# Decoder layers with memory attention, latent attention, convolution and gated feed-forward blocks

A Trainium2 kernel in raw Bass, and a series of changes to it. Each change is traced through the code, then its result is given.

The kernel carries 512 token columns in `XT` through three mixers with memory attention and four gated feed-forward blocks, with RMS norms between them. Weights arrive by DMA in units of eight 128 by 128 tiles in the `RAW` buffers, and the scalar and vector engines split each unit into a high part `WH` and a low part `WL`, so that `dense` issues three matmuls per tile into rotating PSUM banks. Each engine has a `Queue` of instructions and waits that is filled in Python and played in a block at the end; a token is a semaphore with the count that a signalled instruction reaches. `Ring` buffers and `bank_free` store the tokens that the next user must wait for, and `Queue.wait` drops a wait whose count that queue has already waited for. Generators held in `tasks` let `head_norm`, `to_rows` and similar work issue their second half at a later `tick()`.

## The inputs

The reference program's inputs, by name, type and shape:

~~~text
x: float32 [1, 512, 1024]
mem: float32 [1, 256, 1024]
positions: int32 [1, 512]
norm_mix: float32 [2, 1024]
norm_ffn: float32 [2, 1024]
w_out: float32 [2, 1024, 1024]
mem_norm: float32 [1024]
w_mem_kv: float32 [1024, 512]
mem_q_gain: float32 [2, 64]
mem_k_gain: float32 [2, 64]
fox_w_in: float32 [1, 1024, 2572]
fox_b_f: float32 [1, 12]
fox_q_gain: float32 [1, 64]
fox_k_gain: float32 [1, 64]
mla_w_in: float32 [1, 1024, 672]
mla_qa_norm: float32 [1, 256]
mla_kva_norm: float32 [1, 128]
mla_w_q_up: float32 [1, 256, 1152]
mla_w_kv_up: float32 [1, 128, 1536]
mla_q_gain: float32 [1, 96]
mla_k_gain: float32 [1, 96]
moba_w_in: float32 [0, 1024, 2560]
moba_q_gain: float32 [0, 64]
moba_k_gain: float32 [0, 64]
ffn_w_up: float32 [2, 1024, 5632]
ffn_conv_w: float32 [2, 3, 5632]
ffn_conv_b: float32 [2, 5632]
ffn_w_down: float32 [2, 2816, 1024]
mem_2: float32 [1, 256, 1024]
positions_2: int32 [1, 512]
g_ffn1_2: float32 [1, 1024]
w_ffn1_gate_2: float32 [1, 1024, 2816]
w_ffn1_up_2: float32 [1, 1024, 2816]
w_ffn1_down_2: float32 [1, 2816, 1024]
g_mix_2: float32 [1, 1024]
w_in_2: float32 [1, 1024, 1536]
g_q_2: float32 [1, 64]
g_k_2: float32 [1, 64]
sinks_2: float32 [1, 8]
w_dw_2: float32 [1, 31, 256]
b_dw_2: float32 [1, 256]
g_conv_ln_2: float32 [1, 256]
b_conv_ln_2: float32 [1, 256]
g_mem_2: float32 [1, 1024]
w_mem_kv_2: float32 [1, 1024, 512]
g_mq_2: float32 [1, 64]
g_mk_2: float32 [1, 64]
w_out_2: float32 [1, 1024, 1024]
g_ffn2_2: float32 [1, 1024]
w_ffn2_gate_2: float32 [1, 1024, 2816]
w_ffn2_up_2: float32 [1, 1024, 2816]
w_ffn2_down_2: float32 [1, 2816, 1024]
~~~

## The kernel

This version passes the check below. Parts that the changes do not touch are left out, as marked.

~~~python
from contextlib import ExitStack
import numpy as np
from concourse import mybir
F32 = mybir.dt.float32
F32R = mybir.dt.float32r
BF16 = mybir.dt.bfloat16
I32 = mybir.dt.int32
ALU = mybir.AluOpType
ACT = mybir.ActivationFunctionType
AX = mybir.AxisListType.X
T = 512
MEM = 256
D = 1024
KC = D // 128
FF = 2816
FC = FF // 128
HALF = FC // 2
EPS = 1e-6
NEG = -1.0e30
UT = 8
NRAW = 4
NSPL = 2
AHEAD = 1
TABLES = "natural_log_exp_and_others"
PI = float(np.pi)
C1 = 6.28125
C2 = float(np.float32(int((2 * np.pi - C1) * 2 ** 20) / 2 ** 20))
C3 = float(2 * np.pi - C1 - C2)
def weight_plan():
    t = []
    def out(name, layer, col, rows=8, row0=0):
        for k in range(rows):
            t.append((name, layer, row0 + 128 * k, col))
    def ffn(gate, up, down, layer, off):
        for s in range(2):
            for p in range(HALF):
                c = 128 * (HALF * s + p)
                out(gate, layer, c)
                out(up, layer, off + c)
            for c in range(8):
                out(down, layer, 128 * c, HALF, 128 * HALF * s)
    for name in ("w_mem_kv", "w_mem_kv_2"):
        for c in range(4):
            out(name, 0, 128 * c)
    for c in range(21):
        out("fox", 0, 128 * c)
    for c in range(8):
        out("w_out", 0, 128 * c)
    ffn("ffn_w_up", "ffn_w_up", "ffn_w_down", 0, FF)
    for c in range(6):
        out("mla", 0, 128 * c)
    for c in range(9):
        out("mla_q", 0, 128 * c, 2)
    for c in range(12):
        out("mla_kv", 0, 128 * c, 1)
    for c in range(8):
        out("w_out", 1, 128 * c)
    ffn("ffn_w_up", "ffn_w_up", "ffn_w_down", 1, FF)
    ffn("w_ffn1_gate_2", "w_ffn1_up_2", "w_ffn1_down_2", 0, 0)
    for c in range(12):
        out("w_in_2", 0, 128 * c)
    for c in range(8):
        out("w_out_2", 0, 128 * c)
    ffn("w_ffn2_gate_2", "w_ffn2_up_2", "w_ffn2_down_2", 0, 0)
    return t
PARAMS = [("mix0", 8), ("mix1", 8), ("nf0", 8), ("nf1", 8), ("memn", 8), ("f1", 8), ("mix2", 8), ("memn2", 8),
# ... lines 67 to 70 left out
def param_plan():
    at, n = {}, 0
    for name, k in PARAMS:
        at[name] = n
        n += k
    return at, n
class Queue:
    def __init__(self, sem):
        self.sem, self.ops, self.n, self.seen = sem, [], 0, {}
    def __call__(self, fn, *after, signal=True):
        self.wait(*after)
        self.ops.append((fn, self.sem if signal else None))
        if signal:
            self.n += 1
        return (self.sem, self.n) if signal else None
    def wait(self, *after):
        for a in after:
            if isinstance(a, list):
                self.wait(*a)
            elif a is not None and self.seen.get(a[0], 0) < a[1]:
                self.seen[a[0]] = a[1]
                self.ops.append((None, a))
    def play(self, eng):
        for fn, what in self.ops:
            if fn is None:
                eng.wait_ge(*what)
            else:
                ins = fn(eng)
                if what is not None:
                    ins.then_inc(what, 1)
class Ring:
    def __init__(self, items):
        self.items, self.free, self.at = items, [[] for _ in items], -1
    def take(self):
        self.at = (self.at + 1) % len(self.items)
        return self.at, self.items[self.at], self.free[self.at]
def program(nc, io):
    with ExitStack() as ctx:
        def sb(name, shape, dt=F32):
            return ctx.enter_context(nc.sbuf_tensor(name, shape, dt))
        def sem(name):
            return ctx.enter_context(nc.semaphore(name))
        PA, NPAR = param_plan()
        plan = weight_plan()
        n_units = (len(plan) + UT - 1) // UT
        pe, dve, act, pool_q, sp = (Queue(sem(n)) for n in ("s_pe", "s_dve", "s_act", "s_pool", "s_sp"))
        s_raw = [sem(f"s_raw{i}") for i in range(NRAW)]
        def pool(fn, *after):
            return pool_q(fn, (pool_q.sem, pool_q.n) if pool_q.n else None, *after)
        def dma(dst, src, s, count, *after):
            sp.wait(*after)
            sp.ops.append((lambda e: e.dma_start(dst, src).then_inc(s, 16), None))
            return (s, count)
        XT = sb("XT", [128, KC, T])
        HNh = sb("HNh", [128, KC, T], F32R)
        HNl = sb("HNl", [128, KC, T], F32R)
        RAW = [sb(f"RAW{i}", [128, 128 * UT]) for i in range(NRAW)]
        WH = [sb(f"WH{i}", [128, 128 * UT], F32R) for i in range(NSPL)]
        WL = [sb(f"WL{i}", [128, 128 * UT], F32R) for i in range(NSPL)]
        PAR = sb("PAR", [128, NPAR])
        CONST = sb("CONST", [128, 640])
        IDENT, ONES, BLK, PM, PB = (CONST[:, 128 * i:128 * i + 128] for i in range(5))
        CB = sb("CB", [128, 384], BF16)
        IDB, MCAUS, MPREV = (CB[:, 128 * i:128 * i + 128] for i in range(3))
        CR = sb("CR", [128, 256], F32R)
        ONESR, BLKR = CR[:, 0:128], CR[:, 128:256]
        sq_parts = Ring([(sb(f"SQH{i}", [128, T], F32R), sb(f"SQL{i}", [128, T], F32R)) for i in range(2)])
        ACC = sb("ACC", [128, T])
        acc_free = [[]]
        EPSC = sb("EPSC", [128, 2])
        ROPE = sb("ROPE", [128, 4, T])
        KMEM = sb("KMEM", [128, 3, 2, MEM])
        VMEM = sb("VMEM", [128, 2, 2, MEM])
        STAT = sb("STAT", [128, 2, 4, 16])
        NSINK = sb("NSINK", [128, 8])
        rs = Ring([sb(f"RS{i}", [128, T]) for i in range(2)])
        sq = Ring([sb(f"SQ{i}", [128, T]) for i in range(2)])
        tmp = Ring([sb(f"TMP{i}", [128, T]) for i in range(3)])
        base = nc.sbuf_base
        mixer = ExitStack()
        def mb(name, shape, dt=F32, stack=mixer):
            return stack.enter_context(nc.sbuf_tensor(name, shape, dt))
        QA = mb("QA", [128, 12, T])
        KA = mb("KA", [128, 12, T])
        VA = mb("VA", [128, 4, 768])
        MQ = mb("MQ", [128, 2, T])
        pp = Ring([mb(f"PP{i}", [128, T]) for i in range(3)])
        pt = Ring([mb(f"PT{i}", [128, T]) for i in range(2)])
        OT = mb("OT", [128, D])
        mixer.close()
        ffn_mem = ExitStack()
        Gh = mb("Gh", [128, HALF, T], F32R, ffn_mem)
        Gl = mb("Gl", [128, HALF, T], F32R, ffn_mem)
        cv = Ring([mb(f"CV{i}", [128, T], F32, ffn_mem) for i in range(4)])
        gf = Ring([mb(f"GF{i}", [128, T], F32, ffn_mem) for i in range(2)])
        ffn_mem.close()
        PS = [ctx.enter_context(nc.psum_tensor(f"PS{i}", [128, T], F32)) for i in range(8)]
        bank_free = [[] for _ in range(8)]
        def par(name, i=0, rows=slice(0, 128), n=1):
            a = PA[name] + i
            return PAR[rows, a:a + n]
        s_par, s_const, s_cb, s_pos, s_x, s_mem = (sem(n) for n in ("s_par", "s_const", "s_cb", "s_pos", "s_x", "s_mem"))
        s_cum, s_out = sem("s_cum"), sem("s_out")
        class Weights:
            def __init__(self):
                self.at = 0
                self.raw_free = {}
                self.used = {}
                self.loaded = -1
                self.ready = {}
            def load_to(self, u):
                while self.loaded < min(u, n_units - 1):
                    self.loaded += 1
                    v = self.loaded
                    dma(RAW[v % NRAW][:, :], io["w"][v], s_raw[v % NRAW], 16 * (v // NRAW + 1),
                        self.raw_free.get(v - NRAW))
            def prepare(self, u):
                if u >= n_units or u in self.ready:
                    return
                r, h, l = RAW[u % NRAW], WH[u % NSPL], WL[u % NSPL]
                landed = (s_raw[u % NRAW], 16 * (u // NRAW + 1))
                a = act(lambda e: e.activation(h[:, :], r[:, :], ACT.Copy), landed, self.used.get(u - NSPL))
                b = dve(lambda e: e.tensor_tensor(l[:, :], r[:, :], h[:, :], ALU.subtract), landed, a,
                        self.used.get(u - NSPL))
                self.raw_free[u] = [a, b]
                self.ready[u] = [a, b]
                self.load_to(u + NRAW)
            def tile(self, key):
                assert plan[self.at] == key, (plan[self.at], key)
                u, j = divmod(self.at, UT)
                if j == 0:
                    for v in range(u, u + AHEAD + 1):
                        self.prepare(v)
                self.at += 1
                last = j == UT - 1 or self.at == len(plan)
                c = slice(128 * j, 128 * j + 128)
                return WH[u % NSPL][:, c], WL[u % NSPL][:, c], self.ready[u], (u if last else None)
        W = Weights()
        tasks = []
        def tick():
            for t in list(tasks):
                try:
                    next(t)
                except StopIteration:
                    tasks.remove(t)
        def start(t):
            tasks.append(t)
        def flush():
            while tasks:
                tick()
        dense_at = [0]
        def dense(name, layer, col, rhs, N=T, row0=0, banks=(0, 1, 2, 3, 4)):
            b = banks[dense_at[0] % len(banks)]
            dense_at[0] += 1
            pe.wait(bank_free[b])
            n = len(rhs)
            for k, (xh, xl, got) in enumerate(rhs):
                wh, wl, ready, last = W.tile((name, layer, row0 + 128 * k, col))
                out = PS[b][:, 0:N]
                pe(lambda e, o=out, a=wh, x=xh, k=k: e.matmul(o, a, x, start=(k == 0), stop=False),
                   ready, got, signal=False)
                pe(lambda e, o=out, a=wh, x=xl: e.matmul(o, a, x, start=False, stop=False), signal=False)
                t = pe(lambda e, o=out, a=wl, x=xh, k=k: e.matmul(o, a, x, start=False, stop=(k == n - 1)),
                       signal=(last is not None or k == n - 1))
                if last is not None:
                    W.used[last] = t
            return b, t
        def split(src, h, l, *after):
            a = act(lambda e: e.activation(h, src, ACT.Copy), *after)
            b = dve(lambda e: e.tensor_tensor(l, src, h, ALU.subtract), a, *after)
            return [a, b]
        def rsqrt(bank, rows, N, scale, done):
            j, R, free = rs.take()
            a = act(lambda e: e.activation(R[rows, 0:N], PS[bank][rows, 0:N], ACT.Ln, bias=EPSC[rows, 0:1],
                                           scale=scale), done, free, t_eps)
            bank_free[bank] = [a]
            a = act(lambda e: e.activation(R[rows, 0:N], R[rows, 0:N], ACT.Exp, scale=-0.5), a)
            return j, R, a
        aux = [0]
        def aux_bank():
            aux[0] += 1
            return 5 + aux[0] % 2
        class ColumnNorm:
            def __init__(self, X, gain, N=T, at=0):
                self.X, self.gain, self.N, self.at0, self.n = X, gain, N, at, 0
                self.fed = []
            def feed(self, c, token):
                N = self.N
                j, S, free = sq.take()
                a = act(lambda e: e.activation(S[:, 0:N], self.X[:, c, 0:N], ACT.Square), token, free)
                self.fed.append(token)
                first, last = self.n == 0, self.n == KC - 1
                self.n += 1
                if first:
                    self.sum = dve(lambda e: e.tensor_copy(ACC[:, 0:N], S[:, 0:N]), a, acc_free[0])
                else:
                    self.sum = dve(lambda e: e.tensor_tensor(ACC[:, 0:N], ACC[:, 0:N], S[:, 0:N], ALU.add), a, self.sum)
                sq.free[j] = [self.sum]
                if last:
                    self.token = pe(lambda e: e.matmul(PS[7][:, 0:N], ONES, ACC[:, 0:N], start=True, stop=True),
                                    self.sum, t_const, bank_free[7])
                    acc_free[0] = [self.token]
            def finish(self, hn_free):
                N, o = self.N, self.at0
                j, R, a = rsqrt(7, slice(0, 128), N, 1.0 / D, self.token)
                out = []
                for c in range(KC):
                    i, B, free = tmp.take()
                    g = dve(lambda e, B=B, c=c: e.scalar_tensor_tensor(
                        B[:, 0:N], self.X[:, c, 0:N], par(self.gain, c), R[:, 0:N], ALU.mult, ALU.mult),
                        a, self.fed, free, t_par)
                    h, l = HNh[:, c, o:o + N], HNl[:, c, o:o + N]
                    t = split(B[:, 0:N], h, l, g, hn_free)
                    tmp.free[i] = t
                    out.append((h, l, t))
                rs.free[j] = [g]
                return out
        def square_sums(S, r, N, ones, a):
            w, (SQH, SQL), free = sq_parts.take()
            t = split(S[r, 0:N], SQH[r, 0:N], SQL[r, 0:N], a, free)
            def sums(j, scale):
                b = aux_bank()
                pe(lambda e: e.matmul(PS[b][:, 0:N], ones[r, :], SQH[r, 0:N], start=True, stop=False), t, t_cr,
                   bank_free[b], signal=False)
                p = pe(lambda e: e.matmul(PS[b][:, 0:N], ones[r, :], SQL[r, 0:N], start=False, stop=True))
                sq_parts.free[w] = [p]
                i, R, free = rs.take()
                x = dve(lambda e: e.tensor_scalar(S[r, 0:N], PS[b][r, 0:N], scale, EPS, ALU.mult, ALU.add), p, t, a)
                bank_free[b] = [x]
                y = act(lambda e: e.activation(R[r, 0:N], S[r, 0:N], ACT.Ln), x, free)
                y = act(lambda e: e.activation(R[r, 0:N], R[r, 0:N], ACT.Exp, scale=-0.5), y)
                z = pool(lambda e: e.tensor_tensor(S[r, 0:N], S[r, 0:N], R[r, 0:N], ALU.mult), y)
                z = dve(lambda e: e.scalar_tensor_tensor(S[r, 0:N], S[r, 0:N], -0.5, R[r, 0:N], ALU.mult, ALU.mult), z)
                z = dve(lambda e: e.scalar_tensor_tensor(R[r, 0:N], S[r, 0:N], 1.5, R[r, 0:N], ALU.add, ALU.mult), z)
                sq.free[j] = [z]
                return i, R, z, x
            return sums
        def head_norm(bank, done, N, scale, outs, res):
            r = slice(0, 128)
            j, S, free = sq.take()
            a = act(lambda e: e.activation(S[:, 0:N], PS[bank][:, 0:N], ACT.Square), done, free)
            sums = square_sums(S, r, N, BLKR, a)
            yield
            i, R, y, a = sums(j, scale)
            got = []
            for rows, gain, dst in outs:
                got.append(dve(lambda e, r=rows, g=gain, d=dst: e.scalar_tensor_tensor(
                    d, PS[bank][r, 0:N], par(g, 0, r), R[r, 0:N], ALU.mult, ALU.mult), y, a, done, t_gain))
            rs.free[i] = got[-1:]
            bank_free[bank] = [a] + got[-1:]
            res.extend(got[-1:])
        def to_rows(bank, done, N, put, res):
            i, B, free = tmp.take()
            a = act(lambda e: e.activation(B[:, 0:N], PS[bank][:, 0:N], ACT.Copy), done, free)
            bank_free[bank] = [a]
            yield
            b = aux_bank()
            for k in range(N // 128):
                p = pe(lambda e, k=k: e.transpose(PS[b][:, 128 * k:128 * k + 128], B[:, 128 * k:128 * k + 128], IDENT),
                       a, t_const, bank_free[b] if k == 0 else [], signal=(k == N // 128 - 1))
            tmp.free[i] = [p]
            t = dve(lambda e: put(e, PS[b][:, 0:N].rearrange("p (k f) -> p k f", f=128)), p)
            bank_free[b] = [t]
            res.append(t)
        def rope(src, got, which, rot, adds, res):
            b = aux_bank()
            p = pe(lambda e: e.matmul(PS[b][:, :], rot, src, start=True, stop=True), got, t_const, bank_free[b])
            i, A, fa = tmp.take()
            k, B, fb = tmp.take()
            x = dve(lambda e: e.tensor_tensor(A[:, :], src, ROPE[:, 2 * which, :], ALU.mult), got, fa, t_rope)
            y = dve(lambda e: e.tensor_tensor(B[:, :], PS[b][:, :], ROPE[:, 2 * which + 1, :], ALU.mult), p, fb, t_rope)
            bank_free[b] = [y]
            for rows, dst in adds:
                z = dve(lambda e, r=rows, d=dst: e.tensor_tensor(d, A[r, :], B[r, :], ALU.add), x, y)
                res.append(z)
            tmp.free[i] = tmp.free[k] = [z]
            return p
        class Item:
            def __init__(self, q, k, masks, nk, vals, slot, got, sink=None):
                self.q, self.k, self.masks, self.nk, self.vals = q, k, masks, nk, vals
                self.slot, self.got, self.sink = slot, got, sink
        sring, tring = [0], [0]
        hn_used = [None]
        def attention(tiles, got_hn):
# ... lines 355 to 357 left out
            def score(i, n, it):
                b = sring[0] % 3
                sring[0] += 1
                pe.wait(bank_free[b], it.got, t_cb)
                p = pe(lambda e: e.matmul(PS[b][:, 0:it.nk], it.q, it.k, start=True, stop=not it.masks),
                       signal=not it.masks)
# ... lines 364 to 379 left out
            def turn(i, n, it, j, P, a):
                b = 3 + tring[0] % 2
                tring[0] += 1
                pe.wait(bank_free[b], a)
                for k in range(it.nk // 128):
                    p = pe(lambda e, k=k: e.transpose(PS[b][:, 128 * k:128 * k + 128], P[:, 128 * k:128 * k + 128],
# ... lines 386 to 394 left out
            def values(i, n, it, m, Q, t):
                b, c = 6 + it.slot // 8, 64 * (it.slot % 8)
                first = it.slot in (0, 8)
                pe.wait(t, it.got, bank_free[b] if n == 0 or it.slot in (0, 8, 12) else [])
                nb = it.nk // 128
                for k in range(nb):
                    p = pe(lambda e, k=k: e.matmul(PS[b][:, c:c + 64], Q[:, 128 * k:128 * k + 128], it.vals[k],
                                                   start=(k == 0), stop=(k == nb - 1)), signal=(k == nb - 1))
                pt.free[m] = [p]
                return p
            def finish(i, p, a):
                St = STAT[:, i % 2]
                items = tiles[i]
                sinks = items[0].sink is not None
                used = sorted(it.slot for it in items)
                runs = [(lo, min(hi, lo + 8)) for lo in (0, 8) for hi in [lo + sum(1 for s in used if lo <= s < lo + 8)] if hi > lo]
                if sinks:
                    x = dve(lambda e: e.tensor_tensor(St[:, 2, 0:8], par("sink", 0, n=8), St[:, 0, 0:8], ALU.add), t_par, a)
                    x = act(lambda e: e.activation(St[:, 2, 0:8], St[:, 2, 0:8], ACT.Exp), x)
                    a = [a, dve(lambda e: e.tensor_tensor(St[:, 1, 0:8], St[:, 1, 0:8], St[:, 2, 0:8], ALU.add), x, a)]
                outs = []
                for lo, hi in runs:
                    r = dve(lambda e, lo=lo, hi=hi: e.reciprocal(St[:, 3, lo:hi], St[:, 1, lo:hi]), a)
                    b, w = 6 + lo // 8, hi - lo
                    free = state.get("ot", [])
                    t = dve(lambda e, b=b, w=w, lo=lo, hi=hi: e.tensor_tensor(
                        OT[:, 64 * lo:64 * hi].rearrange("p (h d) -> p h d", d=64),
                        PS[b][:, 0:64 * w].rearrange("p (h d) -> p h d", d=64),
                        St[:, 3, lo:hi].unsqueeze(2).broadcast_to([128, w, 64]), ALU.mult), r, p, free)
                    bank_free[b] = [t]
                    outs.append((lo, hi, t))
                stat[i] = [t]
                return outs
# ... lines 428 to 447 left out
            A, B = {}, {}
# ... lines 449 to 462 left out
        def chunk_of(c):
            return chunk_map[0](c)
        def project(name, layer, got, norm=None, hn=None):
            rhs = [(HNh[:, c, :], HNl[:, c, :], got) for c in range(KC)]
            for c in range(KC):
                b, p = dense(name, layer, 128 * c, rhs)
                t = dve(lambda e, b=b, c=c: e.tensor_tensor(XT[:, c, :], PS[b][:, :], XT[:, c, :], ALU.add), p)
                bank_free[b] = [t]
                norm.feed(c, t)
                tick()
            return p
        def ffn(gate, up, down, layer, off, rhs, conv, weight, norm):
            g_free = [None]
            for s in range(2):
                parts = [None] * HALF
                def conv_part(b, p, idx, lay, box):
                    k, B, free = cv.take()
                    w = lambda tap: par(f"cw{lay}", 3 * idx + tap)
                    a = act(lambda e: e.activation(B[:, :], PS[b][:, :], ACT.Identity, bias=par(f"cb{lay}", idx),
                                                   scale=w(2)), p, free, t_par)
                    a = dve(lambda e: e.scalar_tensor_tensor(B[:, 1:T], PS[b][:, 0:T - 1], w(1), B[:, 1:T],
                                                             ALU.mult, ALU.add), a, p)
                    a = dve(lambda e: e.scalar_tensor_tensor(B[:, 2:T], PS[b][:, 0:T - 2], w(0), B[:, 2:T],
                                                             ALU.mult, ALU.add), a)
                    bank_free[b] = [a]
                    box.append((k, B, a))
                for q in range(HALF):
# ... lines 490 to 501 left out
                    else:
# ... lines 503 to 507 left out
                        b, p = dense(up, layer, 128 * c, rhs)
                        i, G, free = gf.take()
                        t = dve(lambda e, G=G, A=A, b=b: e.tensor_tensor(G[:, :], A[:, :], PS[b][:, :], ALU.mult),
                                a, p, free)
# ... lines 512 to 514 left out
                    h, l = Gh[:, q, :], Gl[:, q, :]
                    w = split(G[:, :], h, l, t, g_free[0])
                    gf.free[i] = w
                    parts[q] = (h, l, w)
                for c in range(KC):
                    b, p = dense(down, layer, 128 * c, parts, row0=128 * HALF * s)
                    t = dve(lambda e, b=b, c=c: e.scalar_tensor_tensor(XT[:, c, :], PS[b][:, :], weight, XT[:, c, :],
                                                                       ALU.mult, ALU.add), p)
                    bank_free[b] = [t]
                    if s == 1:
                        if norm is not None:
                            norm.feed(c, t)
                        else:
                            dma(io["out"][:, c, :], XT[:, c, :], s_out, 16 * (c + 1), t)
                    tick()
                g_free[0] = p
            return p
        t_par = dma(PAR[:, :], io["par"], s_par, 16)
        t_const = dma(CONST[:, :], io["const"], s_const, 16)
        MT = [QA, KA]
        t_mem = []
        for m in range(2):
            t_mem.append(dma(MT[m][:, 0:8, 0:MEM], io["mem"][m], s_mem, 16 * (m + 1), t_mem))
        W.load_to(1)
        t_x = dma(XT[:, :, :], io["x"], s_x, 16)
        W.load_to(NRAW - 1)
        POS = [VA[:, 0, 0:T].bitcast(I32), OT[:, 0:T].bitcast(I32)]
        t_pos = []
        for m in range(2):
            t_pos.append(dma(POS[m], io["pos"][m], s_pos, 16 * (m + 1), t_pos))
        t_cb = dma(CB[:, :], io["cb"], s_cb, 16)
        t_cr = act(lambda e: e.activation(CR[:, :], CONST[:, 128:384], ACT.Copy), t_const)
        t_eps = pool(lambda e: e.memset(EPSC[:, 0:1], EPS))
        t_one = pool(lambda e: e.memset(EPSC[:, 1:2], 1.0))
        pool(lambda e: e.tensor_scalar(NSINK[:, :], par("sink", 0, n=8), -1.0, None, ALU.mult), t_par)
        t_gain = pool(lambda e: e.tensor_scalar(par("mq0", 0, n=5), par("mq0", 0, n=5), 0.125, None, ALU.mult), t_par)
        t_gain = pool(lambda e: e.tensor_scalar(par("mlaq"), par("mlaq"), 96.0 ** -0.5, None, ALU.mult), t_gain)
        act(lambda e: e.preload_act_table_set(TABLES), signal=False)
        norms, hn = [], []
        for m in range(2):
            nm = ColumnNorm(MT[m], ("memn", "memn2")[m], MEM, MEM * m)
            for c in range(KC):
                nm.feed(c, t_mem[m])
                tick()
            hn.append(nm.finish([]))
        kv_got = [[], []]
        for m in range(2):
            for c in range(4):
                b, p = dense(("w_mem_kv", "w_mem_kv_2")[m], 0, 128 * c, hn[m], MEM)
                if c < 2:
                    dst = [(0, "mk0"), (1, "mk1")] if m == 0 else [(2, "gmk2")]
                    g = head_norm(b, p, MEM, 1 / 64, [(slice(0, 128), gn, KMEM[:, x, c, :]) for x, gn in dst], kv_got[m])
                else:
                    g = to_rows(b, p, MEM, lambda e, s, m=m, c=c: e.tensor_copy(
                        VMEM[:, m, :, 128 * (c - 2):128 * (c - 1)], s), kv_got[m])
                next(g)
                start(g)
                tick()
# ... lines 573 to 577 left out
        def mem_items(i, m, km):
            return [Item(MQ[64 * (h % 2):64 * (h % 2) + 64, h // 2, 128 * i:128 * i + 128],
                         KMEM[64 * (h % 2):64 * (h % 2) + 64, km, h // 2, :], [], MEM,
                         [VMEM[:, m, k, 64 * h:64 * h + 64] for k in range(2)], 12 + h, [mix_got, kv_got[m]])
                    for h in range(4)]
        lo, hi = slice(0, 64), slice(64, 128)
        def go(g):
            try:
                next(g)
                start(g)
            except StopIteration:
                pass
        mix_got = []
        CUM = OT[0:12, 0:T]
        NCUM = OT[0:12, T:2 * T]
# ... lines 593 to 614 left out
        def tables():
            i, PF, free = tmp.take()
            A, N, NF = (VA[:, k, 0:T] for k in (1, 2, 3))
            NI = N.bitcast(I32)
            last = []
            for w in range(2):
                z = dve(lambda e, w=w: e.tensor_copy(PF[:, :], POS[w]), t_pos, free, last)
                a = dve(lambda e, w=w: e.tensor_scalar(A, PF[:, :], par(f"fr{w}"), None, ALU.mult), z, t_par, last)
                for k, quarter in ((0, 0.25), (1, 0.0)):
                    x = dve(lambda e, q=quarter: e.tensor_scalar(NI, A, 1 / (2 * PI), q, ALU.mult, ALU.add), a, last)
                    x = dve(lambda e: e.tensor_copy(NF, NI), x)
                    R = ROPE[:, 2 * w + k, :]
# ... lines 627 to 635 left out
            for k in range(4):
                R = ROPE[:, k, :]
                x = act(lambda e, R=R: e.activation(R, R, ACT.Sin), t_rope[k])
            t_rope[:] = [x]
            act(lambda e: e.preload_act_table_set(TABLES), signal=False)
            return last
        t_va = tables()
        for c in [18] + list(range(18)) + [19, 20]:
            pass
        for n, c in enumerate(range(21)):
# ... lines 646 to 648 left out
            elif c < 13:
                A, g, ch = (QA, "foxq", c - 1) if c < 7 else (KA, "foxk", c - 7)
                go(head_norm(b, p, T, 1 / 64, [(lo, g, A[0:64, 2 * ch, :]), (hi, g, A[0:64, 2 * ch + 1, :])], mix_got))
            elif c < 19:
                ch = c - 13
                go(to_rows(b, p, T, lambda e, s, ch=ch: e.tensor_copy(VA[:, :, 128 * ch:128 * ch + 128], s), mix_got))
            else:
                go(head_norm(b, p, T, 1 / 64, [(slice(0, 128), "mq0", MQ[:, c - 19, :])], mix_got))
            tick()
        flush()
        def full_tiles(rows, m, km):
            return [[Item(QA[rows, h, 128 * i:128 * i + 128], KA[rows, h, 0:128 * (i + 1)], [(128 * i, MCAUS)],
                          128 * (i + 1), [VA[:, k, 64 * h:64 * h + 64] for k in range(i + 1)], h, mix_got)
                     for h in range(12)] + mem_items(i, m, km) for i in range(4)]
        chunk_map[0] = lambda c: c
        got = attention(full_tiles(slice(0, 66), 0, 0), [p])
        norm = ColumnNorm(XT, "nf0")
        p = project("w_out", 0, got, norm)
        hn = norm.finish([p])
        norm = ColumnNorm(XT, "mix1")
        p = ffn("ffn_w_up", "ffn_w_up", "ffn_w_down", 0, FF, hn, True, 1.0, norm)
        act(lambda e: e.preload_act_table_set(TABLES), signal=False)
        hn = norm.finish([p])
        mix_got = []
        lat, krd = [], []
        banks = []
        for c in range(6):
            b, p = dense("mla", 0, 128 * c, hn)
            banks.append((b, p))
            if c == 2:
                i, KR, free = tmp.take()
                a = act(lambda e, b=b: e.activation(KR[:, :], PS[b][:, :], ACT.Copy), p, free)
                bank_free[b] = [a]
            if c < 2:
                go(head_norm(b, p, T, 1 / 64, [(slice(0, 128), "mq1", MQ[:, c, :])], mix_got))
            tick()
        flush()
        p_in = p
        kr = []
        KRR = OT[:, 0:T]
        p_rot = rope(KR[:, :], a, 0, PM, [(slice(0, 128), KRR)], kr)
        tmp.free[i] = [p_rot, kr[-1]]
        tk = pool(lambda e: e.tensor_copy(KA[64:96, :, :], KRR[64:96].unsqueeze(1).broadcast_to([32, 12, T])), kr)
        def latent_norm(chunks, gain, scale):
            bb = aux_bank()
            for n, c in enumerate(chunks):
                b, pc = banks[3 + c]
                j, S, free = sq.take()
                a = act(lambda e, b=b, S=S: e.activation(S[:, :], PS[b][:, :], ACT.Square), pc, free)
                p = pe(lambda e, n=n, S=S: e.matmul(PS[bb][:, :], ONES, S[:, :], start=(n == 0),
                                                    stop=(n == len(chunks) - 1)), a, bank_free[bb] if n == 0 else [])
                sq.free[j] = [p]
            i, R, a = rsqrt(bb, slice(0, 128), T, scale, p)
            for n, c in enumerate(chunks):
                b, pc = banks[3 + c]
                k, B, free = tmp.take()
                g = dve(lambda e, b=b, B=B, n=n: e.scalar_tensor_tensor(B[:, :], PS[b][:, :], par(gain, n), R[:, :],
                                                                        ALU.mult, ALU.mult), a, pc, free)
                bank_free[b] = [g]
                t = split(B[:, :], HNh[:, c, :], HNl[:, c, :], g, p_in)
                tmp.free[k] = t
                lat.append((HNh[:, c, :], HNl[:, c, :], t))
            rs.free[i] = [g]
        latent_norm((0, 1), "qa", 1 / 256)
        latent_norm((2,), "kva", 1 / 128)
        q_raw = [[] for _ in range(12)]
        k_raw = [[tk] for _ in range(12)]
        def copies(b, p, A, c, raw):
            x = act(lambda e: e.activation(A[0:64, 2 * c, :], PS[b][0:64, :], ACT.Copy), p)
            y = dve(lambda e: e.tensor_copy(A[0:64, 2 * c + 1, :], PS[b][64:128, :]), p)
            raw[2 * c].append(x)
            raw[2 * c + 1].append(y)
            bank_free[b] = [x, y]
        def rope_chunk(b, p, r):
            i, B, free = tmp.take()
            a = act(lambda e: e.activation(B[:, :], PS[b][:, :], ACT.Copy), p, free)
            bank_free[b] = [a]
            yield
            res = []
            x = rope(B[:, :], a, 0, PM, [(slice(32 * j, 32 * j + 32), QA[64:96, 4 * r + j, :]) for j in range(4)], res)
            tmp.free[i] = [x, res[-1]]
            for j in range(4):
                q_raw[4 * r + j].append(res[j])
        def norm96(A, h, raw, gain):
            r = slice(0, 96)
            j, S, free = sq.take()
            a = pool(lambda e: e.tensor_tensor(S[r, :], A[r, h, :], A[r, h, :], ALU.mult), raw, free)
            sums = square_sums(S, r, T, ONESR, a)
            yield
            i, R, y, a = sums(j, 1 / 96)
            t = dve(lambda e: e.scalar_tensor_tensor(A[r, h, :], A[r, h, :], par(gain, 0, r), R[r, :], ALU.mult,
                                                     ALU.mult), y, raw, t_gain)
            rs.free[i] = [t]
            mix_got.append(t)
        for c in range(9):
            b, p = dense("mla_q", 0, 128 * c, lat[0:2])
            if c < 6:
                copies(b, p, QA, c, q_raw)
            else:
                go(rope_chunk(b, p, c - 6))
            tick()
        flush()
        for c in range(12):
            b, p = dense("mla_kv", 0, 128 * c, lat[2:3])
            if c < 6:
                copies(b, p, KA, c, k_raw)
                go(norm96(KA, 2 * c, k_raw[2 * c], "mlak"))
                go(norm96(KA, 2 * c + 1, k_raw[2 * c + 1], "mlak"))
            else:
                ch = c - 6
                go(to_rows(b, p, T, lambda e, s, ch=ch: e.tensor_copy(VA[:, :, 128 * ch:128 * ch + 128], s), mix_got))
                go(norm96(QA, 2 * ch, q_raw[2 * ch], "mlaq"))
                go(norm96(QA, 2 * ch + 1, q_raw[2 * ch + 1], "mlaq"))
            tick()
        flush()
        got = attention(full_tiles(slice(0, 96), 0, 1), [p])
        norm = ColumnNorm(XT, "nf1")
        p = project("w_out", 1, got, norm)
        hn = norm.finish([p])
        norm = ColumnNorm(XT, "f1")
        p = ffn("ffn_w_up", "ffn_w_up", "ffn_w_down", 1, FF, hn, True, 1.0, norm)
        act(lambda e: e.preload_act_table_set(TABLES), signal=False)
        hn = norm.finish([p])
        norm = ColumnNorm(XT, "mix2")
        p = ffn("w_ffn1_gate_2", "w_ffn1_up_2", "w_ffn1_down_2", 0, 0, hn, False, 0.5, norm)
        act(lambda e: e.preload_act_table_set(TABLES), signal=False)
        hn = norm.finish([p])
        mix_got = []
        HP = KA[:, 0:4, :].rearrange("p h t -> p (h t)")
        HW = T + 30
        HX = [HP[:, 0:HW], HP[:, HW:2 * HW]]
        CA = [KA[:, 4, :], KA[:, 5, :]]
        SG = [KA[:, 6, :], KA[:, 7, :]]
        zero = [pool(lambda e, c=c: e.memset(HX[c][:, 0:30], 0.0), p) for c in range(2)]
        q_rot = [[] for _ in range(5)]
        def rotated(n):
            res = []
            yield
            yield
            rope(QA[:, n, :], q_rot[n], 1, PB, [(slice(0, 128), QA[:, n, :])], res)
            mix_got.extend(res)
# ... lines 790 to 816 left out
        def conformer():
# ... lines 818 to 837 left out
            for n in range(2):
                p = pe(lambda e, n=n: e.matmul(PS[b][:, :], ONES, SG[n], start=(n == 0), stop=(n == 1)), a,
                       bank_free[b] if n == 0 else [])
            j, R, x = rsqrt(b, slice(0, 128), T, 1 / 256, p)
            for n in range(2):
                t[n] = dve(lambda e, n=n: e.scalar_tensor_tensor(CA[n], CA[n], par("lg", n), R[:, :], ALU.mult,
                                                                 ALU.mult), x, t[n])
            rs.free[j] = [t[1]]
            conv_done.extend(t)
        conv_done = []
        cf = conformer()
        next(cf)
        start(cf)
        blk = []
        for i in range(4):
            k0 = max(0, i - 1)
            nk = 128 * (i + 1 - k0)
            masks = [(0, MPREV), (128, MCAUS)] if i else [(0, MCAUS)]
            items = []
            for h in range(8):
                r = lo if h < 4 else hi
                items.append(Item(QA[r, h % 4, 128 * i:128 * i + 128], QA[r, 4, 128 * k0:128 * k0 + nk], masks, nk,
                                  [VA[:, k0 + k, 64 * (h // 4):64 * (h // 4) + 64] for k in range(nk // 128)],
# ... lines 861 to 864 left out
            blk.append(items + mem)
        chunk_map[0] = lambda c: c if c < 4 else c + 2
        got = attention(blk, [p_in])
        for n in range(2):
            a = act(lambda e, n=n: e.activation(SG[n], CA[n], ACT.Silu, bias=par("lb", n)), conv_done)
            got.extend(split(SG[n], HNh[:, 4 + n, :], HNl[:, 4 + n, :], a, p_in))
        act(lambda e: e.preload_act_table_set(TABLES), signal=False)
        norm = ColumnNorm(XT, "f2")
        p = project("w_out_2", 0, got, norm)
        hn = norm.finish([p])
        ffn("w_ffn2_gate_2", "w_ffn2_up_2", "w_ffn2_down_2", 0, 0, hn, False, 0.5, None)
        sp.wait((s_out, 16 * KC))
        assert W.at == len(plan)
        block = ctx.enter_context(nc.Block())
        block.tensor(pe.play)
        block.vector(dve.play)
        block.scalar(act.play)
        block.gpsimd(pool_q.play)
        block.sync(sp.play)
def lay_out(x):
    f = {k: np.asarray(v) for k, v in x.items()}
    fox = f["fox_w_in"][0]
    pad = np.zeros((D, 116), fox.dtype)
    mla = f["mla_w_in"][0]
    kr = mla[:, 384:416]
    qu = f["mla_w_q_up"][0].reshape(256, 12, 96)
    kvu = f["mla_w_kv_up"][0].reshape(128, 12, 128)
    w2 = f["w_in_2"][0]
    q2 = w2[:, 0:512].reshape(D, 2, 4, 64).transpose(0, 2, 1, 3).reshape(D, 512)
    src = {
        "w_mem_kv": f["w_mem_kv"], "w_mem_kv_2": f["w_mem_kv_2"][0],
        "fox": np.concatenate([fox[:, 2304:2316], pad, fox[:, :2304], fox[:, 2316:]], 1),
        "mla": np.concatenate([mla[:, 416:], kr, kr, kr, kr, mla[:, :384]], 1),
# ... lines 898 to 901 left out
    def tile(key):
        name, layer, r, c = key
        a = src[name] if name in src else f[name][layer]
        return a[r:r + 128, c:c + 128]
    plan = weight_plan()
# ... lines 907 to 910 left out
    def cols(a):
        return a.reshape(-1, 128).T
    def twice(a):
        return np.concatenate([a, a]).reshape(128, 1)
    def rows(a):
        return np.concatenate([a, np.zeros(128 - a.size, a.dtype)]).reshape(128, 1)
# ... lines 917 to 919 left out
    p = {
# ... lines 921 to 931 left out
        "fr0": np.tile(fr0, 8).reshape(128, 1), "fr1": np.concatenate([half, half]).reshape(128, 1),
# ... lines 933 to 937 left out
    def chunks(a):
        return a.T.reshape(8, 128, -1).transpose(1, 0, 2)
    eye = np.eye(128, dtype=np.float32)
    blk = np.kron(np.eye(2), np.ones((64, 64)))
    def rot(width, half):
        m = np.zeros((128, 128))
        for g in range(0, 128, width):
            for j in range(half):
                m[g + j + half, g + j] = -1.0
                m[g + j, g + j + half] = 1.0
        return m
# ... lines 949 to 956 left out
def kernel(**inputs):
    import concourse.bacc as bacc
    from concourse.bass_utils import run_bass_kernel_spmd as run
    nc = bacc.Bacc("TRN2", target_bir_lowering=False, num_devices=1)
    laid = {k: np.ascontiguousarray(v) for k, v in lay_out(inputs).items()}
    io = {k: nc.dram_tensor(f"in_{k}", v.shape, mybir.dt.from_np(v.dtype), kind="ExternalInput").ap()
          for k, v in laid.items()}
    io["out"] = nc.dram_tensor("out_x", (128, KC, T), F32, kind="ExternalOutput").ap()
    program(nc, io)
    r = run(nc, [{f"in_{k}": v for k, v in laid.items()}], core_ids=[0])
    got = r.results[0]["out_x"]
    return np.ascontiguousarray(got.transpose(1, 0, 2).reshape(D, T).T)[None]
~~~

## The check

Each version is built for the chip and then run in the instruction-level simulator with its race detector on. The run must end, and the outputs must be finite and agree with the reference within bounds. A version can fail by a data race (a PSUM bank conflict among them), a semaphore race, a deadlock, NaN or inf, wrong values, a read of memory that it has not written, or a refusal by the build. The simulator fills memory that was never written with NaN and refuses most reads of bytes that still belong to an earlier tile.

## Change 1, to the kernel above

~~~diff
--- before.py
+++ after.py
@@ -261,17 +261,17 @@
                 self.fed.append(token)
                 first, last = self.n == 0, self.n == KC - 1
                 self.n += 1
-                if first:
-                    self.sum = dve(lambda e: e.tensor_copy(ACC[:, 0:N], S[:, 0:N]), a, acc_free[0])
-                else:
-                    self.sum = dve(lambda e: e.tensor_tensor(ACC[:, 0:N], ACC[:, 0:N], S[:, 0:N], ALU.add), a, self.sum)
-                sq.free[j] = [self.sum]
-                if last:
-                    self.token = pe(lambda e: e.matmul(PS[7][:, 0:N], ONES, ACC[:, 0:N], start=True, stop=True),
-                                    self.sum, t_const, bank_free[7])
-                    acc_free[0] = [self.token]
+                def later():
+                    yield
+                    self.token = pe(lambda e: e.matmul(PS[7][:, 0:N], ONES, S[:, 0:N], start=first, stop=last),
+                                    a, t_const, bank_free[7] if first else [])
+                    sq.free[j] = [self.token]
+                t = later()
+                next(t)
+                start(t)
             def finish(self, hn_free):
                 N, o = self.N, self.at0
+                flush()
                 j, R, a = rsqrt(7, slice(0, 128), N, 1.0 / D, self.token)
                 out = []
                 for c in range(KC):
~~~

`ColumnNorm.feed` now sums the squares with eight matmuls into `PS[7]`, each issued by a deferred task `later`, instead of adding them in `ACC`, and `finish` calls `flush()` first. Two things are to be checked: whether each `sq` buffer is retaken only after `later` has recorded its reader in `sq.free[j]`, and whether nothing else touches `PS[7]` between the first and last matmul of a sum.

The `sq` ring has 2 buffers and `feed` takes one per chunk. `next(t)` stops `later` at its `yield`, `start(t)` queues it, and the next `tick()` resumes it. The memory norms, `project` and the `s == 1` loop of `ffn` all call `tick()` after each `feed`, so the matmul is issued and `sq.free[j] = [self.token]` is stored before the next `feed` takes a buffer. `S`, `j`, `a`, `first` and `last` are fresh in each call. The next `Square` into a buffer waits for the matmul that read it.

A sum is eight matmuls into `PS[7]`: `start` is true at the first, `stop` at the eighth. The `dense` calls between them use banks 0 to 4, and `aux_bank` returns 5 or 6. The `values` of `attention` use 6 and 7, but `attention` has returned before `project` feeds, and the first matmul waits for `bank_free[7]`. `rsqrt` waits for the eighth token; the Trainium skill's TensorE page states that matmuls complete in program order, so that token covers all eight. The `Ln` token then guards the bank for the next sum.

Verdict: it passes the check.

Result: the version passed the check.

## Change 2, on top of change 1

This one passes the check and is taken as given; a later change starts from it.

~~~diff
--- before.py
+++ after.py
@@ -18,9 +18,9 @@
 EPS = 1e-6
 NEG = -1.0e30
 UT = 8
-NRAW = 4
-NSPL = 2
-AHEAD = 1
+NRAW = 5
+NSPL = 3
+AHEAD = 2
 TABLES = "natural_log_exp_and_others"
 PI = float(np.pi)
 C1 = 6.28125
@@ -113,10 +113,8 @@
         PA, NPAR = param_plan()
         plan = weight_plan()
         n_units = (len(plan) + UT - 1) // UT
-        pe, dve, act, pool_q, sp = (Queue(sem(n)) for n in ("s_pe", "s_dve", "s_act", "s_pool", "s_sp"))
+        pe, dve, act, pool, sp = (Queue(sem(n)) for n in ("s_pe", "s_dve", "s_act", "s_pool", "s_sp"))
         s_raw = [sem(f"s_raw{i}") for i in range(NRAW)]
-        def pool(fn, *after):
-            return pool_q(fn, (pool_q.sem, pool_q.n) if pool_q.n else None, *after)
         def dma(dst, src, s, count, *after):
             sp.wait(*after)
             sp.ops.append((lambda e: e.dma_start(dst, src).then_inc(s, 16), None))
@@ -132,11 +130,6 @@
         IDENT, ONES, BLK, PM, PB = (CONST[:, 128 * i:128 * i + 128] for i in range(5))
         CB = sb("CB", [128, 384], BF16)
         IDB, MCAUS, MPREV = (CB[:, 128 * i:128 * i + 128] for i in range(3))
-        CR = sb("CR", [128, 256], F32R)
-        ONESR, BLKR = CR[:, 0:128], CR[:, 128:256]
-        sq_parts = Ring([(sb(f"SQH{i}", [128, T], F32R), sb(f"SQL{i}", [128, T], F32R)) for i in range(2)])
-        ACC = sb("ACC", [128, T])
-        acc_free = [[]]
         EPSC = sb("EPSC", [128, 2])
         ROPE = sb("ROPE", [128, 4, T])
         KMEM = sb("KMEM", [128, 3, 2, MEM])
@@ -285,37 +278,19 @@
                     out.append((h, l, t))
                 rs.free[j] = [g]
                 return out
-        def square_sums(S, r, N, ones, a):
-            w, (SQH, SQL), free = sq_parts.take()
-            t = split(S[r, 0:N], SQH[r, 0:N], SQL[r, 0:N], a, free)
-            def sums(j, scale):
-                b = aux_bank()
-                pe(lambda e: e.matmul(PS[b][:, 0:N], ones[r, :], SQH[r, 0:N], start=True, stop=False), t, t_cr,
-                   bank_free[b], signal=False)
-                p = pe(lambda e: e.matmul(PS[b][:, 0:N], ones[r, :], SQL[r, 0:N], start=False, stop=True))
-                sq_parts.free[w] = [p]
-                i, R, free = rs.take()
-                x = dve(lambda e: e.tensor_scalar(S[r, 0:N], PS[b][r, 0:N], scale, EPS, ALU.mult, ALU.add), p, t, a)
-                bank_free[b] = [x]
-                y = act(lambda e: e.activation(R[r, 0:N], S[r, 0:N], ACT.Ln), x, free)
-                y = act(lambda e: e.activation(R[r, 0:N], R[r, 0:N], ACT.Exp, scale=-0.5), y)
-                z = pool(lambda e: e.tensor_tensor(S[r, 0:N], S[r, 0:N], R[r, 0:N], ALU.mult), y)
-                z = dve(lambda e: e.scalar_tensor_tensor(S[r, 0:N], S[r, 0:N], -0.5, R[r, 0:N], ALU.mult, ALU.mult), z)
-                z = dve(lambda e: e.scalar_tensor_tensor(R[r, 0:N], S[r, 0:N], 1.5, R[r, 0:N], ALU.add, ALU.mult), z)
-                sq.free[j] = [z]
-                return i, R, z, x
-            return sums
         def head_norm(bank, done, N, scale, outs, res):
-            r = slice(0, 128)
             j, S, free = sq.take()
             a = act(lambda e: e.activation(S[:, 0:N], PS[bank][:, 0:N], ACT.Square), done, free)
-            sums = square_sums(S, r, N, BLKR, a)
             yield
-            i, R, y, a = sums(j, scale)
+            b = aux_bank()
+            p = pe(lambda e: e.matmul(PS[b][:, 0:N], BLK, S[:, 0:N], start=True, stop=True),
+                   a, t_const, bank_free[b])
+            sq.free[j] = [p]
+            i, R, a = rsqrt(b, slice(0, 128), N, scale, p)
             got = []
             for rows, gain, dst in outs:
                 got.append(dve(lambda e, r=rows, g=gain, d=dst: e.scalar_tensor_tensor(
-                    d, PS[bank][r, 0:N], par(g, 0, r), R[r, 0:N], ALU.mult, ALU.mult), y, a, done, t_gain))
+                    d, PS[bank][r, 0:N], par(g, 0, r), R[r, 0:N], ALU.mult, ALU.mult), a, done, t_gain))
             rs.free[i] = got[-1:]
             bank_free[bank] = [a] + got[-1:]
             res.extend(got[-1:])
@@ -543,7 +518,6 @@
         for m in range(2):
             t_pos.append(dma(POS[m], io["pos"][m], s_pos, 16 * (m + 1), t_pos))
         t_cb = dma(CB[:, :], io["cb"], s_cb, 16)
-        t_cr = act(lambda e: e.activation(CR[:, :], CONST[:, 128:384], ACT.Copy), t_const)
         t_eps = pool(lambda e: e.memset(EPSC[:, 0:1], EPS))
         t_one = pool(lambda e: e.memset(EPSC[:, 1:2], 1.0))
         pool(lambda e: e.tensor_scalar(NSINK[:, :], par("sink", 0, n=8), -1.0, None, ALU.mult), t_par)
@@ -732,12 +706,14 @@
         def norm96(A, h, raw, gain):
             r = slice(0, 96)
             j, S, free = sq.take()
-            a = pool(lambda e: e.tensor_tensor(S[r, :], A[r, h, :], A[r, h, :], ALU.mult), raw, free)
-            sums = square_sums(S, r, T, ONESR, a)
+            a = act(lambda e: e.activation(S[r, :], A[r, h, :], ACT.Square), raw, free)
             yield
-            i, R, y, a = sums(j, 1 / 96)
+            b = aux_bank()
+            p = pe(lambda e: e.matmul(PS[b][r, :], ONES[r, 0:96], S[r, :], start=True, stop=True), a, bank_free[b])
+            sq.free[j] = [p]
+            i, R, a = rsqrt(b, r, T, 1 / 96, p)
             t = dve(lambda e: e.scalar_tensor_tensor(A[r, h, :], A[r, h, :], par(gain, 0, r), R[r, :], ALU.mult,
-                                                     ALU.mult), y, raw, t_gain)
+                                                     ALU.mult), a, raw, t_gain)
             rs.free[i] = [t]
             mix_got.append(t)
         for c in range(9):
@@ -879,7 +855,7 @@
         block.tensor(pe.play)
         block.vector(dve.play)
         block.scalar(act.play)
-        block.gpsimd(pool_q.play)
+        block.gpsimd(pool.play)
         block.sync(sp.play)
 def lay_out(x):
     f = {k: np.asarray(v) for k, v in x.items()}
~~~

## Change 3, on top of change 2

~~~diff
--- before.py
+++ after.py
@@ -649,7 +649,7 @@
         for c in range(6):
             b, p = dense("mla", 0, 128 * c, hn)
             banks.append((b, p))
-            if c == 2:
+            if c == 3:
                 i, KR, free = tmp.take()
                 a = act(lambda e, b=b: e.activation(KR[:, :], PS[b][:, :], ACT.Copy), p, free)
                 bank_free[b] = [a]
~~~

In the `mla` projection loop, the copy of a projected chunk into `KR`, with its update of `bank_free[b]`, now happens at `c == 3` instead of `c == 2`. Two things are to be checked: whether the chunk copied into `KR` is the one where `lay_out` places the `kr` columns, and whether the banks that `latent_norm` reads keep their chunks until it has read them.

In `lay_out` the `"mla"` source is `[mla[:, 416:], kr, kr, kr, kr, mla[:, :384]]`, with `kr` the 32 columns `mla[:, 384:416]`. `weight_plan` gives it 6 chunks of 128, so 768 - 128 - 384 leaves 256 columns for the first part: chunks 0 and 1. Chunk 2 is the four copies of `kr`, and chunks 3 to 5 are the latents. `latent_norm` agrees, since it reads `banks[3 + c]`. At `c == 3`, `KR` receives the first latent chunk, and nothing reads chunk 2.

The six `dense` calls rotate over five banks, so only chunk 5 takes a bank that an earlier chunk of this loop took, that of chunk 0, which `head_norm` has released. `rope` and the sums use `aux_bank`, and the next `dense` comes after `latent_norm` has set `bank_free[b] = [g]`. The copy into `KR` only reads the bank, so the latents stay correct.

`rope` rotates the wrong chunk into `KRR`, and `KA[64:96, :, :]` takes `KRR[64:96]` for all 12 heads. A third of the 96 rows of every key is then unrelated data. `norm96` scales by it and `full_tiles(slice(0, 96), 0, 1)` scores with it, so the output is finite but wrong.

Verdict: it gives wrong values.

Result: the version gave wrong values.

~~~text
output 0 (1, 512, 1024): relative error 6.124e-01 (under 2e-2 is asked for); farthest at (0, 315, 385): -8.022504806518555 for 40.702911376953125
~~~

## Change 4, to the kernel above

~~~diff
--- before.py
+++ after.py
@@ -732,12 +732,14 @@
         def norm96(A, h, raw, gain):
             r = slice(0, 96)
             j, S, free = sq.take()
-            a = pool(lambda e: e.tensor_tensor(S[r, :], A[r, h, :], A[r, h, :], ALU.mult), raw, free)
-            sums = square_sums(S, r, T, ONESR, a)
+            a = act(lambda e: e.activation(S[r, :], A[r, h, :], ACT.Square), raw, free)
             yield
-            i, R, y, a = sums(j, 1 / 96)
+            b = aux_bank()
+            p = pe(lambda e: e.matmul(PS[b][r, :], ONES[r, 0:96], S[r, :], start=True, stop=True), a, bank_free[b])
+            sq.free[j] = [p]
+            i, R, a = rsqrt(b, r, T, 1 / 96, p)
             t = dve(lambda e: e.scalar_tensor_tensor(A[r, h, :], A[r, h, :], par(gain, 0, r), R[r, :], ALU.mult,
-                                                     ALU.mult), y, raw, t_gain)
+                                                     ALU.mult), a, raw, t_gain)
             rs.free[i] = [t]
             mix_got.append(t)
         for c in range(9):
~~~

`norm96` now squares on the scalar engine, sums with one fp32 matmul over `ONES[r, 0:96]`, and calls `rsqrt`, leaving out `square_sums` and its refinement steps. Two things are to be checked: whether the matmul's read of `ONES` is ordered after the `CONST` load although `t_const` is not named, and whether `S` and `R` are retaken only after their last reads, as `sq.free[j]` and `rs.free[i]` record.

The matmul that closes each `ColumnNorm` sum waits for `self.sum, t_const, bank_free[7]` on the PE queue, and the first of these belongs to the memory norms, ahead of any `norm96`. It becomes a `wait_ge` in the one PE program and sets `seen` for `s_const` to 16, so naming `t_const` again would emit nothing. One DMA raises `s_const`, and no printed line writes `CONST` afterwards. `ONES[r, 0:96]` is loaded when it is read.

Each `mla_kv` trip starts two `norm96` generators, which take the 2 `sq` buffers; `tick()` then resumes both, so both `sq.free[j] = [p]` are stored before the next trip takes one. `p` is the only reader of `S`. In `rsqrt`, `Ln` waits for `p` and the free list of `R`, `Exp` waits for `Ln`, and the closing vector instruction waits for `Exp`. That instruction is the last reader of `R` and goes into `rs.free[i]`. It overwrites `A[r, h, :]` in place, but `Exp` follows `p` and `p` follows the `Square`, so the earlier read is finished. The sum over 96 rows with scale 1/96 and `EPS` gives the norm required.

Verdict: it passes the check.

Result: the version passed the check.
